# A change to a kernel

A Trainium2 kernel in raw Bass. Each change is traced through the code before it is run; then its result is given, and at the end why.

## The inputs

From the reference program:

~~~python
D_MODEL = 1024
BATCH = 1
SEQ = 512
DEPTH = 2
CHUNK = 64
N_MIXERS = 2
RWKV_HEAD = 64
RWKV_HEADS = D_MODEL // RWKV_HEAD
DECAY_LORA = 64
AAA_LORA = 64
MV_LORA = 32
GATE_LORA = 160
GN_EPS = 64e-5
CONV_WIDTH = 31
FFN_CONV_WIDTH = 3
D_FF = 2816
MEM_TOKENS = 256
XATTN_HEADS = 4
XATTN_HEAD_DIM = D_MODEL // XATTN_HEADS
NORM_EPS = 1e-6
LN_EPS = 1e-5
DEPTH_2 = 1
Q_BLOCK = 128
GLA_HEADS = 4
GLA_DK = 64
GLA_DV = 128
GLA_LOWRANK = 16
GLA_TAU = 16.0
FOX_HEADS = 8
FOX_HD = 64
CONV_W = 3
EPS = 1e-6
GLA_WIDTH = GLA_HEADS * GLA_DV
FOX_WIDTH = FOX_HEADS * FOX_HD
IN_SPLITS = (GLA_HEADS * GLA_DK, GLA_HEADS * GLA_DK, GLA_WIDTH, GLA_WIDTH, GLA_LOWRANK,
             FOX_WIDTH, FOX_WIDTH, FOX_WIDTH, FOX_HEADS, D_MODEL, D_MODEL)
IN_COLS = sum(IN_SPLITS)
IN_OFFSETS = tuple(int(v) for v in np.cumsum(IN_SPLITS)[:-1])
_drawn_inputs = setup_inputs
def setup_inputs(seed=0):
    out = dict(first_inputs(seed))
    for name, value in second_inputs(seed + 1).items():
        if name != "x":
            out[name + "_2"] = value
    return out
def setup_inputs(seed=0):
    import zlib
    import numpy as np
    out = dict(_drawn_inputs(seed))
    spreads = {}
    factors = {'mem_norm_g': 4.211,
     'norm_xattn_g': 6.365,
     'rwkv_w1': 2.908,
     'rwkv_w2': 2.832,
     'rwkv_ln_b': 3.326,
     'conv_b_in': 4.234,
     'conv_ln_b': 4.352,
     'conv_b_out': 2.736,
     'norm_mix_g_2': 3.566,
     'gla_alpha_b_2': 3.462,
     'gla_out_norm_g_2': 8.0,
     'fox_q_norm_g_2': 8.0,
     'fox_k_norm_g_2': 8.0,
     'gate_b_2': 3.801,
     'norm_ffn_g_2': 12.033,
     'conv_b_2': 16.646,
     'norm_final_g_2': 7.821}
    for name, (base, spread) in spreads.items():
        noise = np.random.default_rng([zlib.crc32(name.encode()), seed]).standard_normal(out[name].shape)
        drawn = base * np.exp(spread * noise) if base else spread * noise
        out[name] = __import__('jax').numpy.asarray(drawn.astype(out[name].dtype))
    for name, factor in factors.items():
        out[name] = (out[name] * factor).astype(out[name].dtype)
    return out
~~~

## The kernel

This version passes the check below. Parts that the changes do not touch are left out, as marked.

~~~python
from contextlib import ExitStack
import numpy as np
import concourse.bass as bass
from concourse import mybir
F32 = mybir.dt.float32
F32R = mybir.dt.float32r
ALU = mybir.AluOpType
ACT = mybir.ActivationFunctionType
AX = mybir.AxisListType
P = 128
D = 1024
KT = D // P
T = 512
MEM = 256
# ... lines 15 to 17 left out
SLOTS = 4
CH = 64
NCH = T // CH
CONVW = 31
HALF = 256
# ... lines 23 to 36 left out
UNIT0 = {}
_u = 0
for _name, _n in STREAM:
    UNIT0[_name] = _u
# ... lines 41 to 60 left out
def constants():
# ... lines 62 to 82 left out
    centre = f((s + 64) % P == t) - f((s // 64) != (t // 64)) / 64
# ... lines 84 to 97 left out
class Chain:
    def __init__(self, eng, sem):
        self.eng, self.sem, self.base, self.n, self.at = eng, sem, 0, 0, None
    def step(self, ins):
        ins.then_inc(self.sem, 1)
        self.n += 1
    def wait(self, back=0):
        v = self.base + self.n - back
        self.eng.wait_ge(self.sem, v if self.at is None else self.at + v)
    def enter(self, i, stride):
        self.base, self.n, self.at = self.base + self.n, 0, i * stride
    def leave(self, rounds, stride):
        assert self.n == stride, (self.n, stride)
        self.base, self.n, self.at = self.base + stride * rounds, 0, None
# ... lines 112 to 118 left out
    def norm(self, stage, split=True):
        n = KT if split else 0
        self.take(stage, sq=KT, rstd=1, split=n, val=n)
    def __call__(self, stage, what):
        return self.first[stage, what]
def build_program(nc, dram):
    plan = Plan()
# ... lines 126 to 132 left out
        plan.take(stage, tile=n)
# ... lines 134 to 172 left out
    with ctx:
# ... lines 174 to 176 left out
        def at(name, shape, dtype, offset):
            assert offset + size(shape) <= nc.sbuf_usable_end, (name, offset)
            return nc.alloc_sbuf_tensor_at(name, shape, dtype, offset=offset)
# ... lines 180 to 183 left out
        def sem(name):
            return ctx.enter_context(nc.semaphore(name))
# ... lines 186 to 191 left out
        acth = place("acth", [P, KT, T], F32R)
        actl = place("actl", [P, KT, T], F32R)
# ... lines 194 to 198 left out
        tmp = place("tmp", [P, 2, T])
        sq_at = cursor[0]
        sq = place("sq", [P, 2, T])
        rstd_at = cursor[0]
        rstd = place("rstd", [P, T])
        zone = cursor[0]
        ident, ones, blk64 = (common[:, j * P:(j + 1) * P] for j in range(3))
        b_eps, b_ln, b_gn, b_rn, b_q, b_eps2 = (eps[:, j:j + 1] for j in range(6))
# ... lines 207 to 209 left out
        def pc(name, k=0):
            c = k + PCOL[name]
            return par[:, c:c + 1] if isinstance(c, int) else par[:, bass.ds(c, 1)]
        cursor[0] = zone
        seqs = place("seqs", [P, 5, 16, 4, CH])
        seq = {n: seqs[:, j] for j, n in enumerate("wakrv")}
        v_at = cursor[0] - 16384
        yx_at = cursor[0]
        mixl = {0: place("mixl", [P, KT, T], F32R), 1: actl, 2: at("mixl_a", [P, KT, T], F32R, zone + 16384)}
        mixh = {0: at("mixh", [P, KT, T], F32R, v_at), 1: acth, 2: at("mixh_w", [P, KT, T], F32R, zone)}
        MIX_TO = {"k": 1, "w": 2, "r": 0, "a": 2, "g": 2, "v": 1}
        bsel = at("bsel", [P, 4, P], F32, rstd_at)
        gmidh = place("gmidh", [P, 2, T], F32R)
        gmidl = place("gmidl", [P, 2, T], F32R)
        mid_at = cursor[0]
        bonus = place("bonus", [8, 2, T])
        midh, midl = at("midh", [P, T], F32R, mid_at), at("midl", [P, T], F32R, mid_at + 2048)
        mid_all, gmid_all = at("mid_all", [P, T], F32, mid_at + 2048), at("gmid_all", [P, 2, T], F32, mid_at - 4096)
        plast = place("plast", [P, 16, 4])
        selk = place("selk", [P, 4, 8])
        kk, cs = (at("prep_" + n, [P, 4, T], F32, xt_at + 8192 * j) for j, n in enumerate(("kk", "cs")))
# ... lines 231 to 233 left out
        room = [[act_at, act_at + 32768], [yx_at, yx_at + 16384], [xt_at, xt_at + 16384], [tmp_at, tmp_at + 10240]]
        def core(name, shape):
            r = next(r for r in room if r[0] + size(shape) <= r[1])
            r[0] += size(shape)
            return at("core_" + name, shape, F32, r[0] - size(shape))
        def both(name, *shape):
            return [core(f"{name}{g}", [P, *shape, CH]) for g in range(2)]
        c_core = place("c_core", [P, 7, CH])
        m_n16, m_a, m_be, ident64 = c_core[:, 0, :], c_core[:, 1:4, :], c_core[:, 4:6, :], c_core[:, 6, :]
        ND, AN0, CC, AT, TF, XX, UU, SS, VS = (both(n, 4) for n in ("nd", "an", "cc", "at", "tf", "x", "u", "s", "vs"))
# ... lines 244 to 252 stand in the diff
        vtok = place("vtok", [P, 2, D])
        delta1 = place("delta1", [P, 2, T])
        smax, snegm, ssum, srec = (place("soft_" + n, [P, 4, 4]) for n in ("max", "negm", "sum", "rec"))
        cursor[0] = zone + 32768
        mem = place("mem", [P, KT, MEM])
        memh = place("memh", [P, KT, MEM], F32R)
        query = place("query", [P, KT, T])
        prob = place("prob", [P, 2, 4, MEM])
        probt = place("probt", [P, 2, 2, T])
        assert cursor[0] == yx_at
        cursor[0] = yx_at + 2048
# ... lines 264 to 266 left out
        headl = at("headl", [P, KT, T], F32R, zone + 32768)
        cursor[0] = zone
# ... lines 269 to 272 left out
        delta2 = at("delta2", [P, 2, T], F32, cu_at)
        acc_y, acc_x = (at("acc_" + n, [P, T], F32, cu_at + 8256 + 2048 * j) for j, n in enumerate("yx"))
        cursor[0] = zone + 49152
# ... lines 276 to 313 left out
        bank = [psum[:, i, :] for i in range(8)]
# ... lines 315 to 318 left out
        def key_square(j):
            return sq[:, j, :] if j < 2 else tmp[:, j - 2, :] if j < 4 else kk[:, j - 4, :]
        raw_in = [sem(f"raw_in{i}") for i in range(SLOTS)]
        x_in = [sem(f"x_in{j}") for j in range(4)]
        par_in, common_in, selk_in, ccore_in, cpost_in, xagain_in = (
            sem(n) for n in ("par_in", "common_in", "selk_in", "ccore_in", "cpost_in", "xagain_in"))
        split_hi = sem("split_hi")
        split_done = sem("split_done")
        units_used = sem("units_used")
        tile_full = sem("tile_full")
        evacuated = sem("evacuated")
# ... lines 330 to 332 left out
        val_ready, hi_ready, lo_ready = sem("val_ready"), sem("hi_ready"), sem("lo_ready")
        mid_split = sem("mid_split")
        x_ready = sem("x_ready")
        sum_mm, acc_ready = sem("sum_mm"), sem("acc_ready")
        dve_chain, act_chain = sem("dve_chain"), sem("act_chain")
        bsel_in, kss_ready, rn_ready, bsel_mm, kk_ready = (
            sem(n) for n in ("bsel_in", "kss_ready", "rn_ready", "bsel_mm", "kk_ready"))
        scan_ready, decay_ready = sem("scan_ready"), sem("decay_ready")
# ... lines 341 to 348 stand in the diff
        vt_mm, vt_ready = sem("vt_mm"), sem("vt_ready")
        sc_mm, smax_ready, p_exp, p_ready = sem("sc_mm"), sem("smax_ready"), sem("p_exp"), sem("p_ready")
        pt_mm, pt_v, pt_a = sem("pt_mm"), sem("pt_v"), sem("pt_a")
        conv_ready, gate_ready = sem("conv_ready"), sem("gate_ready")
        diag_ready, tap_mm, tap_ready = sem("diag_ready"), sem("tap_mm"), sem("tap_ready")
        pad_ready, sig_ready, glu_ready, u_ready, mean_mm, uc_ready = (
# ... lines 355 to 365 left out
        UC = SLOTS
        SC = 2
        def numbered(names, per=1, first=()):
            done = list(first) + [(what, c + ahead) for c in range(-1, NCH) for what, ahead in names
                                  if 0 <= c + ahead < NCH and (what, c + ahead) != ("S", NCH - 1)]
            return {step: per * (n + 1) for n, step in enumerate(done)}
        IN_AT = numbered((("M2", 1), ("M4", 1), ("M8", 1), ("T4", 1), ("S", 0), ("AM", 1), ("T32", 1), ("KM", 1)), 2)
        X_AT = numbered((("X", 0), ("U", 0), ("N", 2), ("Y", 0), ("TT", 1), ("T32", 1), ("Z", 1), ("T64", 1)), 2, [("N", 0)])
        ACT_AT = numbered((("M2", 1), ("X", 0), ("M4", 1), ("U", 0), ("M8", 1), ("Y", 0), ("TT", 1), ("AM", 1),
                           ("Z", 1), ("KM", 1), ("AN", 2)), 1, [("AN", 0)])
        DVE_AT = numbered((("M4", 1), ("M8", 1), ("T4", 1), ("S", 0), ("CC", 1), ("N", 2), ("T32", 1), ("BE", 1), ("T64", 1)),
# ... lines 377 to 387 left out
        def _(sp):
            for j in range(4):
                sp.dma_start(xt[:, 2 * j:2 * j + 2, 1:T + 1], dram["x"][:, 2 * j:2 * j + 2, :]).then_inc(x_in[j], 16)
            sp.dma_start(common[:, :], dram["c_common"]).then_inc(common_in, 16)
            sp.dma_start(par[:, :], dram["par"]).then_inc(par_in, 16)
            with sp.Fori(0, UNITS // SLOTS) as i:
                for s in range(SLOTS):
                    sp.wait_ge(split_done, i * SLOTS + s + 1)
                    sp.dma_start(raw[:, s, :], dram["weights"][i * SLOTS + s]).then_inc(raw_in[s], 16)
        @block.gpsimd
        def _(pool):
# ... lines 399 to 421 left out
            pool.sem_inc(split_done, UC)
# ... lines 423 to 437 left out
        def _(pe):
            pe.sem_inc(units_used, UC)
            pe.sem_inc(sq_used, SC)
            pe.sem_inc(bonus_mm, SC)
            def product(out, slot, b, hi, lo, start, stop, rows=slice(0, P)):
                w_h, w_l = wh[rows, slot, b * P:(b + 1) * P], wl[rows, slot, b * P:(b + 1) * P]
                for w, m, first, last in ((w_h, hi, start, False), (w_h, lo, False, False), (w_l, hi, False, stop)):
                    for n in range(0, out.shape[1], HALF):
                        ins = pe.matmul(out[:, n:n + HALF], w, m[:, n:n + HALF], start=first and n == 0,
                                        stop=last and n + HALF >= out.shape[1])
                return ins
# ... lines 449 to 454 left out
            def dense(stage, source, hi, lo, n=T, units=None, skip=0, also=None):
                u0, t0 = UNIT0[stage] + skip, plan(stage, "tile") + skip
# ... lines 457 to 480 left out
            def down(stage, source, hi, lo):
                u0, t0 = UNIT0[stage], plan(stage, "tile")
# ... lines 483 to 519 left out
            u, t0, f0 = UNIT0["w2a2"], plan("w2a2", "tile"), plan("w2a2", "full")
# ... lines 521 to 628 left out
            def core_round(i, c, n):
# ... lines 630 to 667 left out
                for g in range(2):
                    if n:
                        pe.wait_ge(core_a[g], when(ACT_AT, "M4", i, 1))
                        pe.wait_ge(core_v[g], when(DVE_AT, "M4", i, 1))
# ... lines 672 to 680 left out
                for g in range(2):
                    if n:
                        pe.wait_ge(core_a[g], when(ACT_AT, "M8", i, 1))
                        pe.wait_ge(core_v[g], when(DVE_AT, "M8", i, 1))
# ... lines 685 to 699 left out
                for g in range(2):
                    if c:
                        pe.wait_ge(core_a[g], when(ACT_AT, "Y", i, 0))
                        pe.wait_ge(core_v[g], when(DVE_AT, "S", i, 0))
                    else:
                        pe.wait_ge(core_v[g], when(DVE_AT, "T4", i, 1))
# ... lines 706 to 710 left out
                def keys_free(g):
                    if n > 1:
                        pe.wait_ge(core_v[g], when(DVE_AT, "N", i, 2))
                    else:
                        pe.wait_ge(core_v[g], when(DVE_AT, "CC", i, 1))
# ... lines 716 to 727 left out
                pe.wait_ge(core_v[0], when(DVE_AT, "T32", i, 1))
# ... lines 729 to 734 left out
                pe.wait_ge(core_v[1], when(DVE_AT, "T32", i, 1))
# ... lines 736 to 753 left out
            for g in range(2):
                for q in range(4):
                    core_n(g, q, lambda q: seq["a"][:, 8 * g, q, :], lambda q: seq["w"][:, 8 * g, q, :])
            core_round(-1, 0, 2)
            with pe.Fori(0, NCH - 2) as i:
                core_round(i, 2, 2)
            core_round(NCH - 2, 2, 1)
            core_round(NCH - 1, 2, 0)
# ... lines 762 to 794 stand in the diff
            def values_by_token(l):
                for mt in range(2):
                    for c in range(2):
                        for j in range(4):
                            ins = pe.transpose(bank[4 + 2 * mt + c][:, j * P:(j + 1) * P],
                                               vals[:, 4 * c + j, mt * P:(mt + 1) * P], ident)
                        ins.then_inc(vt_mm, 1)
# ... lines 802 to 808 left out
            def attention(l):
# ... lines 810 to 816 left out
                if l == 0:
                    dense("q0", "norm_x0", acth, actl, units=4)
# ... lines 819 to 821 left out
                    dense("q0", "norm_x0", acth, actl, units=4, skip=4)
# ... lines 823 to 834 left out
                for h in range(4):
# ... lines 836 to 850 left out
                    for dt in range(2):
# ... lines 852 to 856 left out
                        ins.then_inc(tile_full, 1)
# ... lines 858 to 903 left out
            def hybrid():
# ... lines 905 to 1045 left out
                u0, t0 = UNIT0["branch"], plan("branch", "tile")
# ... lines 1047 to 1070 left out
        def _(act):
# ... lines 1072 to 1075 left out
            def weight_high(u, i=None, per=SLOTS):
                if isinstance(i, int):
                    u, i = u + i * per, None
                    if u >= UNITS:
                        return
                s = u % SLOTS
                if i is None:
                    act.wait_ge(units_used, u + 1)
                    act.wait_ge(raw_in[s], 16 * (u // SLOTS) + 16)
                else:
                    act.wait_ge(units_used, i * per + (u + 1))
                    act.wait_ge(raw_in[s], i * (16 * (per // SLOTS)) + (16 * (u // SLOTS) + 16))
                    hold()
                act.activation(wh[:, s, :], raw[:, s, :], ACT.Identity).then_inc(split_hi, 1)
# ... lines 1090 to 1119 left out
            def high_part(stage, to, n=T, count=KT):
                g0, v0 = plan(stage, "split"), plan(stage, "val")
# ... lines 1122 to 1127 left out
            def bank_of(t):
                return bank[t % 4]
            def used(stage, j=0):
                act.wait_ge(units_used, UNIT0[stage] + j + 1 + UC)
            def seq_tile(stage, i, name, j):
                used(stage, i)
                act.activation(seq[name][:, 8 * (j // 4):8 * (j // 4) + 8, j % 4, :],
                               bank_of(plan(stage, "tile") + i).rearrange("p (c t) -> p c t", t=CH),
                               ACT.Identity).then_inc(evacuated, 1)
                weight_high(UNIT0[stage] + i + SLOTS)
# ... lines 1138 to 1142 left out
            def deltas(stage, buf, per, bias=None, skip=0, count=8):
                t0, x0 = plan(stage, "tile"), plan(stage, "x") + skip
                with act.Fori(0, count // 4) as i:
                    for s in range(4):
# ... lines 1147 to 1149 left out
                        act.activation(buf[:, s % 2, :], bank_of(t0 + s)[:, :], ACT.Identity,
                                       bias=bias(i * 4 + s) if bias else 0.0).then_inc(evacuated, 1)
                        weight_high(UNIT0[stage] + skip + s + SLOTS, i)
            def deltas_normed(stage, buf, per, norm, gain=None, split=True, bias=None, h=acth):
                t0, x0, sq0 = plan(stage, "tile"), plan(stage, "x"), plan(norm, "sq")
                g0, v0 = (plan(norm, "split"), plan(norm, "val")) if split else (0, 0)
                n = 2 if gain else 1
                def four(i):
                    for s in range(4):
# ... lines 1159 to 1163 left out
                        act.activation(buf[:, s % 2, :], bank_of(t0 + s)[:, :], ACT.Identity,
                                       bias=bias(i * 4 + s) if bias else 0.0).then_inc(evacuated, 1)
                        weight_high(UNIT0[stage] + (s + 1) * per - 1 + SLOTS, i, 4 * per)
                        act.wait_ge(x_ready, i * 4 + (x0 + s + 1 + SC))
                        for j in range(n):
                            act.wait_ge(sq_used, i * (4 * n) + (sq0 + n * s + j + 1))
                            hold()
                            act.activation(sq[:, (n * s + j) % 2, :], x(i * 4 + s), ACT.Square,
                                           scale=pc(gain, i * 4 + s) if j else 1.0).then_inc(sq_ready, 1)
# ... lines 1173 to 1238 left out
            t0, f0 = plan("w2a2", "tile"), plan("w2a2", "full")
            for j in range(KT):
                act.wait_ge(tile_full, f0 + 2 * j + 2)
                for h, (to, bias) in enumerate((("w", "w0"), ("a", "a0"))):
                    act.activation(seq[to][:, 8 * (j // 4):8 * (j // 4) + 8, j % 4, :],
                                   bank_of(t0 + 2 * j + h).rearrange("p (c t) -> p c t", t=CH),
                                   ACT.Sigmoid, bias=pc(bias, j)).then_inc(evacuated, 1)
# ... lines 1246 to 1248 left out
            for j in range(KT):
                act.activation(key_square(j).rearrange("p (c t) -> p c t", t=CH), tile_of("k", j), ACT.Square,
                               scale=pc("k_k", j)).then_inc(sq_ready, 1)
# ... lines 1252 to 1254 left out
            chain.wait()
            act.activation(bonus[0:8, :, :], bonus[0:8, :, :], ACT.Exp, bias=eps[0:8, 3:4], scale=-0.5).then_inc(rn_ready, 1)
            def key_factor(k):
                act.activation(tmp[:, k % 2, :].rearrange("p (c t) -> p c t", t=CH), tile_of("a", k), ACT.Identity,
                               scale=pc("k_a", k), bias=omu[:, k + 6 * KT:k + 6 * KT + 1]).then_inc(factor_ready, 1)
            def powers(k):
# ... lines 1261 to 1267 left out
                act.activation(tile_of("w", k), tile_of("w", k), ACT.Exp, scale=-RSQRT_E).then_inc(decay_ready, 1)
# ... lines 1269 to 1271 left out
                seq_tile("rv"[j // KT], j % KT, "rv"[j // KT], j % KT)
                if j in POWERS_AFTER:
                    powers(POWERS_AFTER[j])
            def core_evac(g, to, b, c0, c1):
                src = psum.rearrange("p b t -> p (b t)")[:, (4 * g + b) * T + c0:(4 * g + b) * T + c1]
                act.activation(to, src.rearrange("p (j t) -> p j t", t=CH), ACT.Identity).then_inc(core_a[g], 1)
            def wide(buf):
                return buf.rearrange("p m q t -> p (m q) t")
            def core_copies(i, c, n):
# ... lines 1281 to 1287 left out
                for g in range(2):
                    if n:
# ... lines 1290 to 1292 left out
                        act.wait_ge(core_v[g], when(DVE_AT, "M4", i, 1))
# ... lines 1294 to 1301 left out
                if c:
                    for g in range(2):
                        act.wait_ge(core_x[g], when(X_AT, "Y", i, 0))
                        core_evac(g, seq["r"][:, i + 8 * g, :, :], 2, 0, 256)
                if not n:
                    return
                for g in range(2):
                    act.wait_ge(core_x[g], when(X_AT, "TT", i, 1))
                    core_evac(g, wide(TBZ[g][:, 1:3]), 1, 0, 512)
                    act.wait_ge(core_v[g], when(DVE_AT, "CC", i, 1))
                    core_evac(g, AT[g][:, :, :], 2, 256, 512)
                for g in range(2):
# ... lines 1314 to 1316 left out
                    act.activation(KTV[g].rearrange("p j (b q) t -> p b j (q t)", b=2),
                                   psum[:, 4 * g + 2:4 * g + 4, 256:512].rearrange("p b (j t) -> p b j t", j=2),
                                   ACT.Identity).then_inc(core_a[g], 1)
                    if n > 1:
                        next_blocks(g, i, 2)
            def next_blocks(g, i, ahead):
                act.wait_ge(core_v[g], when(DVE_AT, "N", i, ahead))
                act.activation(wide(AN[g]), wide(AN_NEXT[g]), ACT.Identity).then_inc(core_a[g], 1)
            for g in range(2):
                next_blocks(g, -1, 1)
            core_copies(-1, 0, 2)
# ... lines 1328 to 1370 stand in the diff
                high_part("norm_mem0", memh, MEM)
            deltas("o", delta0, 1, count=4)
            act.wait_ge(mem_in, 16)
            memory_norm()
            deltas("o", delta0, 1, skip=4, count=4)
            def evac(stage, to, func=ACT.Identity, n=T, count=None, skip=0, bias=None):
                u0, t0 = UNIT0[stage] + skip, plan(stage, "tile") + skip
                with act.Fori(0, (count or dict(STREAM)[stage]) // 4) as i:
                    for s in range(4):
                        act.wait_ge(units_used, i * 4 + (u0 + s + 1 + UC))
                        hold()
                        act.activation(to(i * 4 + skip + s), bank_of(t0 + s)[:, 0:n], func).then_inc(evacuated, 1)
                        weight_high(u0 + s + SLOTS, i)
            def stream_norm(l):
# ... lines 1385 to 1390 left out
                high_part(stage, acth)
            def values_by_token(l):
                for j in range(4):
                    act.wait_ge(vt_mm, 4 * l + j + 1)
                    act.activation(vtok[:, j // 2, (j % 2) * T:(j % 2 + 1) * T], bank[4 + j],
                                   ACT.Identity).then_inc(vt_ready, 1)
            def memory_side():
# ... lines 1398 to 1400 left out
                act.wait_ge(lo_ready, plan("norm_mem0", "split") + KT + SC)
                for part, kept in enumerate((memh, meml)):
                    act.dma_start(dram["memn"][part], kept[:, :, :].bitcast(F32)).then_inc(mem_out, 16)
                evac("kv0", lambda k: vals[:, k - 8, :], n=MEM, count=8, skip=8)
                values_by_token(0)
            def attention(l):
                def exps(h):
                    act.wait_ge(smax_ready, 4 * l + h + 1)
                    for tt in range(4):
                        ins = act.activation(prob[:, h % 2, tt, :],
                                             bank[4 + tt // 2][:, (tt % 2) * MEM:(tt % 2 + 1) * MEM], ACT.Exp,
                                             bias=snegm[:, h, tt:tt + 1], scale=1.0 / 16,
# ... lines 1413 to 1426 left out
                for h in range(4):
                    act.wait_ge(pt_mm, 4 * l + h + 1)
                    act.activation(probt[:, h % 2, 1, :], bank[7], ACT.Identity).then_inc(pt_a, 1)
                    if h < 2:
                        exps(h + 2)
                    for j in range(2 * h, 2 * h + 2):
                        t = plan(f"heads{l}", "tile") + j
                        act.wait_ge(tile_full, plan(f"heads{l}", "full") + j + 1)
                        act.wait_ge(lo_ready, g0 + j + 1)
                        act.activation(tmp[:, (g0 + j) % 2, :], bank_of(t), ACT.Identity).then_inc(evacuated, 1)
                        act.wait_ge(evacuated, t + 1 + UC)
                        act.activation(headh[:, j, :], tmp[:, (g0 + j) % 2, :], ACT.Identity).then_inc(hi_ready, 1)
                deltas_normed(f"xo{l}", delta1, 1, f"norm_ffn{l}")
            def ffn(l):
                total_rms(f"norm_ffn{l}")
                up, c0 = f"up{l}", plan(f"up{l}", "conv")
                g0, v0 = plan(up, "split"), plan(up, "val")
                per = 2 if l < 2 else 1
                with act.Fori(0, FT // 2) as i:
# ... lines 1446 to 1451 left out
                    for s in range(2):
                        act.wait_ge(val_ready, i * 2 + (v0 + s + 1))
                        hold()
                        act.activation(hidh[:, i * 2 + s, :], tmp[:, (g0 + s) % 2, :],
                                       ACT.Identity).then_inc(hi_ready, 1)
# ... lines 1457 to 1460 left out
            def convolution():
# ... lines 1462 to 1466 left out
                def gates(k):
# ... lines 1468 to 1470 left out
                    act.activation(glu[:, k, :], glu[:, k, :], ACT.Sigmoid,
                                   bias=pc("conv_b_in", k + KT)).then_inc(sig_ready, 1)
                def diagonals(k0):
                    for k in (k0, k0 + 1):
                        if k >= 4:
                            act.wait_ge(tap_mm, k - 3)
                        for j in range(PETAPS):
                            ins = act.activation(diag[k % 2][:, j, :], ident, ACT.Identity,
                                                 scale=pc("conv_dw", k * CONVW + j))
# ... lines 1480 to 1532 left out
            def hybrid():
# ... lines 1534 to 1580 left out
                def fox_rms(j):
# ... lines 1582 to 1586 left out
                    for s in range(2):
                        chain.wait(1 - s)
                        act.activation(frs[:, s, :], frs[:, s, :], ACT.Exp, bias=b_q if j < 4 else 0.0,
                                       scale=-0.5).then_inc(frs_ready, 1)
# ... lines 1591 to 1627 left out
                def fox_exps(h):
# ... lines 1629 to 1631 left out
                    for qt in range(4):
                        b, o = ((4, 0), (4, P), (5, 0), (6, 0))[qt]
                        n = (qt + 1) * P
                        ins = act.activation(fp[:, h % 2, FOX_OFF[qt]:FOX_OFF[qt] + n], bank[b][:, o:o + n], ACT.Exp,
                                             bias=fneg[:, h, qt:qt + 1], accum_out=fsum[:, h, qt:qt + 1])
# ... lines 1637 to 1658 left out
                g0, v0 = plan("branch", "split"), plan("branch", "val")
# ... lines 1660 to 1682 left out
        def _(dve):
# ... lines 1684 to 1688 left out
            mul, add, sub = ALU.mult, ALU.add, ALU.subtract
            def bank_of(t):
                return bank[t % 4]
            def lows(stage, h, l, i, n=T):
                g = plan(stage, "split")
                for s in range(2):
                    dve.wait_ge(hi_ready, i * 2 + (g + s + 1))
                    dve.tensor_tensor(l[:, i * 2 + s, 0:n], tmp[:, (g + s) % 2, 0:n],
                                      h[:, i * 2 + s, 0:n].bitcast(F32), sub).then_inc(lo_ready, 1)
# ... lines 1698 to 1784 left out
            def seq_tile(name, half, q):
                return seq[name][:, 8 * half:8 * half + 8, q, :]
            def chunks(ap):
                return ap.rearrange("p (c t) -> p c t", t=CH)
            def cumulate(k):
                half, q = divmod(k, 4)
# ... lines 1791 to 1817 left out
            def decays(k):
                half, q = divmod(k, 4)
# ... lines 1820 to 1859 left out
            def core_first(g, back):
                chain.wait(back)
                dve.tensor_tensor(T1M[g][:, 0, :, :], ND[g][:, :, :], every(ident64), add).then_inc(core_v[g], 1)
            def core_add(g, b, half, to, other):
                dve.tensor_tensor(to, quarter(bank[4 * g + b], half), other, add).then_inc(core_v[g], 1)
            def core_state(g, i):
# ... lines 1866 to 1869 left out
                chain.wait()
                dve.tensor_tensor(s_, s_, keep, mul).then_inc(core_v[g], 1)
            def core_sums(i, c, n):
# ... lines 1873 to 1881 left out
                def outputs_mask(g):
                    dve.wait_ge(core_in[g], when(IN_AT, "AM", i, 1))
                    dve.tensor_tensor(CC[g][:, :, :], quarter(bank[4 * g + 2], 0), every(m_be[:, 1, :]),
                                      mul).then_inc(core_v[g], 1)
                def merged(g):
# ... lines 1887 to 1889 left out
                    dve.tensor_tensor(TBZ[g][:, 1, :, :], quarter(bank[4 * g + 1], 1), TBZ[g][:, 1, :, :],
                                      add).then_inc(core_v[g], 1)
# ... lines 1892 to 1918 left out
                for g in range(2):
                    dve.wait_ge(core_a[g], when(ACT_AT, "KM", i, 1))
                    for j in range(2):
                        ins = dve.tensor_tensor(
                            BE[g][:, j, :, :].rearrange("p (b q) t -> p b q t", b=2),
                            psum[:, 4 * g + 2:4 * g + 4, j * P:(j + 1) * P].rearrange("p b (q t) -> p b q t", t=CH),
                            m_be[:, j, :].rearrange("p (b q t) -> p b q t", b=1, q=1).to_broadcast([P, 2, 2, CH]), mul)
                    ins.then_inc(core_v[g], 1)
                    dve.wait_ge(core_x[g], when(X_AT, "T64", i, 1))
# ... lines 1928 to 1931 left out
                core_between(g, 0)
                core_between(g, 1)
                core_first(g, 0)
            core_sums(-1, 0, 2)
            with dve.Fori(0, NCH - 2) as i:
                chain.enter(i, 4)
# ... lines 1938 to 1966 stand in the diff
                normed("norm_mem0", lambda k: mem[:, k, :], lambda k: pc("mem_norm_g", k), memh, meml, MEM)
            residual("o", delta0, count=4)
            memory_norm()
            residual("o", delta0, skip=4, count=4)
            def attention(l):
                if l == 0:
                    normed("norm_x0", x, lambda k: pc("norm_xattn_g", k))
                else:
                    dve.wait_ge(rstd_ready, plan("norm_x1", "rstd") + 1)
                def queries(j0, j1):
                    for j in range(j0, j1):
                        dve.wait_ge(units_used, UNIT0["q1"] + j + 1 + UC)
                        dve.tensor_tensor(query[:, j, :], bank_of(plan("q1", "tile") + j), rstd[:, :],
                                          mul).then_inc(evacuated, 1)
                def soft_max(h):
                    dve.wait_ge(sc_mm, 4 * l + h + 1)
                    chain.step(dve.tensor_reduce(smax[:, h, :], psum[:, 4:6, :].rearrange(
                        "p b (a m) -> p (b a) m", m=MEM), AX.X, ALU.max))
                    chain.wait()
                    dve.tensor_scalar(snegm[:, h, :], smax[:, h, :], -1.0 / 16, None, mul).then_inc(smax_ready, 1)
                def head_lows(h):
                    for j in range(2 * h, 2 * h + 2):
                        dve.wait_ge(hi_ready, g0 + j + 1)
                        dve.tensor_tensor(headl[:, j, :], tmp[:, (g0 + j) % 2, :], headh[:, j, :].bitcast(F32),
                                          sub).then_inc(lo_ready, 1)
# ... lines 1992 to 2000 left out
                for h in range(4):
# ... lines 2002 to 2004 left out
                    chain.wait()
# ... lines 2006 to 2016 left out
            def ffn(l):
                dve.memset(cu[:, :, 0:2], 0.0).then_inc(pad_ready, 1)
                dve.wait_ge(pad_ready, l + 1)
                t0, u0, c0 = plan(f"up{l}", "tile"), UNIT0[f"up{l}"], plan(f"up{l}", "conv")
                g0, v0 = plan(f"up{l}", "split"), plan(f"up{l}", "val")
                dve.wait_ge(rstd_ready, plan(f"norm_ffn{l}", "rstd") + 1)
                def scaled(i, s):
                    dve.wait_ge(units_used, i * 4 + (u0 + s + 1 + UC))
                    if l < 2 or s % 2 == 0:
                        dve.wait_ge(conv_ready, i * 4 + (c0 + s + 1) if l < 2 else i * 2 + (c0 + s // 2 + 1 + UC - 2))
                    else:
                        dve.wait_ge(val_ready, i * 2 + (v0 - 1 + s // 2))
                    dve.tensor_tensor(cu[:, s, 2:T + 2], bank_of(t0 + s), rstd[:, :], mul).then_inc(evacuated, 1)
# ... lines 2030 to 2032 left out
                with dve.Fori(0, FT // 2) as i:
# ... lines 2034 to 2040 left out
                    for s in range(4):
                        col = (i * 2 + s // 2) * 3 + ((s % 2) * FT * 3 + l * 2 * FT * 3)
                        to = (cv if s % 2 else cg)[:, s // 2, :]
                        chain.wait(3)
                        chain.step(dve.scalar_tensor_tensor(out=to, in0=cu[:, s, 1:T + 1], scalar=pc("ffn_dw", col + 1),
                                                            in1=to, op0=mul, op1=add))
                    for s in range(4):
                        col = (i * 2 + s // 2) * 3 + ((s % 2) * FT * 3 + l * 2 * FT * 3)
                        to = (cv if s % 2 else cg)[:, s // 2, :]
                        chain.wait(3 - s)
                        dve.scalar_tensor_tensor(out=to, in0=cu[:, s, 0:T], scalar=pc("ffn_dw", col),
                                                 in1=to, op0=mul, op1=add).then_inc(conv_ready, 1)
                    for s in range(2):
                        dve.wait_ge(gate_ready, i * 2 + (c0 // 2 + s + 1))
                        dve.wait_ge(conv_ready, i * 4 + (c0 + 2 * s + 2 + UC))
                        dve.wait_ge(lo_ready, i * 2 + (g0 + s + 1))
# ... lines 2057 to 2171 left out
            def hybrid():
                t0, u0 = plan("in2", "tile"), UNIT0["in2"]
# ... lines 2174 to 2294 left out
                t0, u0, f0 = plan("branch", "tile"), UNIT0["branch"], plan("branch", "full")
# ... lines 2296 to 2308 left out
            def ffn2(scaled):
                t0, v0, g0 = plan("up2", "tile"), plan("up2", "val"), plan("up2", "split")
# ... lines 2311 to 2366 left out
def pack(i):
# ... lines 2368 to 2370 left out
    g2 = padded(g("rwkv_g2")[0], 2 * P, D)
# ... lines 2372 to 2427 left out
def kernel(**inputs):
# ... lines 2429 to 2432 left out
    dram = {n[3:]: nc.dram_tensor(n, a.shape, F32, kind="ExternalInput").ap() for n, a in arrays.items()}
    dram["out"] = nc.dram_tensor("out_x", (P, KT, T), F32, kind="ExternalOutput").ap()
    dram["memn"] = nc.dram_tensor("memn", (2, P, KT, MEM), F32, kind="Internal").ap()
# ... lines 2436 to 2439 left out
~~~

## The check

Each version is built for the chip and then run in the instruction-level simulator with its race detector on. The run must end, and the outputs must be finite and agree with the reference within bounds. A version can fail by a data race, a semaphore race, a deadlock, NaN or inf, wrong values, a read of memory that it has not written, or a refusal by the build. The simulator fills memory that was never written with NaN and refuses most reads of bytes that still belong to an earlier tile.

## Change 1, to the kernel above

~~~diff
--- before.py
+++ after.py
@@ -244,9 +244,10 @@
         T1M, TBZ, WRE = both("t1m", 3, 4), both("tbz", 3, 4), both("wre", 4, 3)
         AN_NEXT, AN, BE, KTV, WA, WR, AK = (both(n, 2, 4) for n in ("an_next", "an12", "be", "ktv", "wa", "wr", "ak"))
         c_post = at("c_post", [P, 5, P], F32, yx_at)
-        grs = at("grs", [P, KT, T], F32, zone)
         delta0 = at("delta0", [P, 2, T], F32, yx_at + 10240)
-        g_all = at("g_all", [P, KT, T], F32, zone + 16384)
+        grs = at("grs", [P, KT, T], F32, zone + 16384)
+        bselr = at("bselr", [8, 4, P], F32R, yx_at + 14336)
+        bonus_h, bonus_l = (at("bonus_" + n, [8, 2, T], F32R, zone + 8192 + 4096 * j) for j, n in enumerate("hl"))
         cursor[0] = zone
         keys = place("keys", [P, KT, MEM])
         vals = place("vals", [P, KT, MEM])
@@ -341,8 +342,8 @@
         bonus_mm, bonus_out, factor_ready = sem("bonus_mm"), sem("bonus_out"), sem("factor_ready")
         prep_done = sem("prep_done")
         core_in, core_x, core_v, core_a, core_s = ([sem(f"core_{e}{g}") for g in range(2)] for e in ("in", "x", "v", "a", "s"))
-        mean_pe, var_pe, post_v, post_sq, post_ln, post_a = (
-            sem(n) for n in ("mean_pe", "var_pe", "post_v", "post_sq", "post_ln", "post_a"))
+        mean_pe, var_pe, post_v, post_sq, post_ln, post_a, post_y, bonus_pe, bonus_split = (
+            sem(n) for n in ("mean_pe", "var_pe", "post_v", "post_sq", "post_ln", "post_a", "post_y", "bonus_pe", "bonus_split"))
         act_held, pe_held = sem("act_held"), sem("pe_held")
         out_in = sem("out_in")
         mem_in, mem_out, mem_back = sem("mem_in"), sem("mem_out"), sem("mem_back")
@@ -762,33 +763,47 @@
             for g in range(2):
                 pe.wait_ge(core_v[g], DVE_AT["T64", NCH - 1])
                 pe.wait_ge(core_a[g], ACT_AT["Y", NCH - 1])
-            for j in range(KT):
-                u, t = UNIT0["g2"] + j // 4, plan("g2", "tile") + j
-                pe.wait_ge(mid_split, 3)
-                if j % 4 == 0:
+            def centre(k):
+                half, q = divmod(k, 4)
+                if k >= 2:
+                    pe.wait_ge(post_y, k - 1)
+                pe.matmul(bank[4 + k % 2], c_post[:, 4, :], seq["r"][:, 8 * half:8 * half + 8, q, :], start=True,
+                          stop=True).then_inc(mean_pe, 1)
+            def variance(k):
+                pe.wait_ge(post_sq, k + 1)
+                if k >= 2:
+                    pe.wait_ge(post_ln, k - 1)
+                pe.matmul(bank[6 + k % 2], blk64, sq[:, k % 2, :], start=True, stop=True).then_inc(var_pe, 1)
+            def bonus_spread(k):
+                half, q = divmod(k, 4)
+                if k >= 4:
+                    pe.wait_ge(post_v, k - 3)
+                for n in range(0, T, HALF):
+                    pe.matmul(bank[k % 4][:, n:n + HALF], bselr[:, q, :], bonus_h[:, half, n:n + HALF], start=n == 0, stop=False)
+                for n in range(0, T, HALF):
+                    ins = pe.matmul(bank[k % 4][:, n:n + HALF], bselr[:, q, :], bonus_l[:, half, n:n + HALF], start=False, stop=n > 0)
+                ins.then_inc(bonus_pe, 1)
+            pe.wait_ge(cpost_in, 16)
+            centre(0)
+            centre(1)
+            pe.wait_ge(bonus_split, 3)
+            for k in range(KT):
+                bonus_spread(k)
+                variance(k)
+                if k + 2 < KT:
+                    centre(k + 2)
+            pe.wait_ge(mid_split, 3)
+            for k in range(KT):
+                u, t = UNIT0["g2"] + k // 4, plan("g2", "tile") + k
+                if k % 4 == 0:
                     split_unit(u)
                 free_bank(t)
+                if k < 4:
+                    pe.wait_ge(post_v, k + 5)
                 for b in range(2):
-                    mm_ = product(bank[t % 4][:, :], u % SLOTS, 2 * (j % 4) + b, gmidh[:, b, :], gmidl[:, b, :],
+                    mm_ = product(bank[t % 4][:, :], u % SLOTS, 2 * (k % 4) + b, gmidh[:, b, :], gmidl[:, b, :],
                                   b == 0, b == 1)
-                mm_.then_inc(units_used if j % 4 == 3 else tile_full, 1)
-            pe.wait_ge(cpost_in, 16)
-            pe.wait_ge(evacuated, plan("g2", "tile") + 8 + UC)
-            for k in range(KT + 2):
-                if k < KT:
-                    half, q = divmod(k, 4)
-                    if k >= 2:
-                        pe.wait_ge(post_v, k - 1)
-                    pe.matmul(bank[k % 2][:, :], c_post[:, 4, :], seq["r"][:, 8 * half:8 * half + 8, q, :], start=True, stop=True)
-                    pe.matmul(bank[6 + k % 2][:, :], c_post[0:8, q, :], bonus[0:8, half, :],
-                              start=True, stop=True).then_inc(mean_pe, 1)
-                if k >= 2:
-                    n = k - 2
-                    pe.wait_ge(post_sq, n + 1)
-                    if n >= 4:
-                        pe.wait_ge(post_ln, n - 3)
-                    pe.matmul(bank[2 + n % 4][:, :], blk64, sq[:, n % 2, :], start=True, stop=True).then_inc(var_pe, 1)
-            pe.wait_ge(post_ln, KT)
+                mm_.then_inc(units_used if k % 4 == 3 else tile_full, 1)
             dense("o", "post", acth, actl, units=4)
             norm_sum("norm_mem0", MEM)
             dense("o", "post", acth, actl, units=4, skip=4)
@@ -1328,43 +1343,57 @@
             with act.Fori(0, NCH - 2) as i:
                 core_copies(i, 2, 2)
             core_copies(NCH - 2, 2, 1)
+            for g in range(2):
+                act.wait_ge(core_v[g], DVE_AT["T64", NCH - 1])
+            act.dma_start(c_post[:, :, :], dram["c_post"].rearrange("p (k m) -> p k m", k=5)).then_inc(cpost_in, 16)
             core_copies(NCH - 1, 2, 0)
             for g in range(2):
-                act.wait_ge(core_v[g], DVE_AT["T64", NCH - 1])
                 act.wait_ge(core_a[g], ACT_AT["Y", NCH - 1])
+            act.wait_ge(cpost_in, 16)
+            act.activation(bselr[:, :, :], c_post[0:8, 0:4, :], ACT.Identity).then_inc(bonus_split, 1)
+            act.activation(bonus_h[:, :, :], bonus[0:8, :, :], ACT.Identity).then_inc(bonus_split, 1)
             act.dma_start(xt[:, :, 1:T + 1], dram["x"]).then_inc(xagain_in, 16)
             act.dma_start(mem[:, :, :], dram["mem"]).then_inc(mem_in, 16)
-            act.dma_start(c_post[:, :, :], dram["c_post"].rearrange("p (k m) -> p k m", k=5)).then_inc(cpost_in, 16)
-            for j in range(KT):
-                if j % 4 == 3:
-                    act.wait_ge(units_used, UNIT0["g2"] + j // 4 + 1 + UC)
-                else:
-                    act.wait_ge(tile_full, plan("g2", "full") + 1 + 3 * (j // 4) + j % 4)
-                act.activation(g_all[:, j, :], bank_of(plan("g2", "tile") + j)[:, :],
-                               ACT.Identity).then_inc(evacuated, 1)
-                if j % 4 == 3:
-                    weight_high(UNIT0["g2"] + j // 4 + SLOTS)
             g0, v0 = plan("post", "split"), plan("post", "val")
-            def post_ln_(k):
-                act.wait_ge(var_pe, k + 1)
-                act.activation(grs[:, k, :], bank[2 + k % 4][:, :], ACT.Ln, bias=b_gn, scale=1.0 / CH).then_inc(post_ln, 1)
-            for k in range(KT):
+            def squared(k):
                 half, q = divmod(k, 4)
-                act.wait_ge(post_v, k + 1)
+                act.wait_ge(mean_pe, k + 1)
                 if k >= 2:
                     act.wait_ge(var_pe, k - 1)
-                act.activation(sq[:, k % 2, :].rearrange("p (c t) -> p c t", t=CH),
-                               seq["r"][:, 8 * half:8 * half + 8, q, :], ACT.Square).then_inc(post_sq, 1)
-                if k >= 2:
-                    post_ln_(k - 2)
-            post_ln_(KT - 2)
-            post_ln_(KT - 1)
-            for k in range(KT):
+                act.activation(sq[:, k % 2, :], bank[4 + k % 2], ACT.Square).then_inc(post_sq, 1)
+                act.activation(seq["r"][:, 8 * half:8 * half + 8, q, :], bank[4 + k % 2].rearrange("p (c t) -> p c t", t=CH),
+                               ACT.Identity, scale=pc("ln_g", k)).then_inc(post_y, 1)
+            def logarithm(k):
+                act.wait_ge(var_pe, k + 1)
+                act.activation(grs[:, k, :], bank[6 + k % 2], ACT.Ln, bias=b_gn, scale=1.0 / CH).then_inc(post_ln, 1)
+            def factor(k):
                 act.wait_ge(post_ln, k + 1)
                 act.activation(grs[:, k, :], grs[:, k, :], ACT.Exp, scale=-0.5).then_inc(post_a, 1)
-            for k in range(KT):
+            def post_high(k):
                 act.wait_ge(val_ready, v0 + k + 1)
                 act.activation(acth[:, k, :], tmp[:, (g0 + k) % 2, :], ACT.Identity).then_inc(hi_ready, 1)
+            for k in range(4):
+                squared(k)
+                if k:
+                    logarithm(k - 1)
+            logarithm(3)
+            for k in range(4, 6):
+                squared(k)
+                factor(2 * k - 8)
+                factor(2 * k - 7)
+            for k in range(6, 8):
+                squared(k)
+                logarithm(k - 2)
+            logarithm(6)
+            logarithm(7)
+            post_high(0)
+            post_high(1)
+            for k in range(4, 8):
+                factor(k)
+            for k in range(2, 8):
+                post_high(k)
+            for k in range(2):
+                weight_high(UNIT0["g2"] + k + SLOTS)
             def memory_norm():
                 square("norm_mem0", lambda k: mem[:, k, :], MEM)
                 rsqrt("norm_mem0", b_eps, MEM)
@@ -1938,29 +1967,40 @@
                 core_sums(i, 2, 2)
                 chain.leave(NCH - 2, 4)
             core_sums(NCH - 2, 2, 1)
+            dve.wait_ge(bonus_split, 2)
+            dve.tensor_tensor(bonus_l[:, :, :], bonus[0:8, :, :], bonus_h[:, :, :].bitcast(F32), sub).then_inc(bonus_split, 1)
+            g0, u0, f0 = plan("post", "split"), UNIT0["g2"], plan("g2", "full")
+            def bonus_value(k):
+                v_ = seq_tile("v", k // 4, k % 4)
+                dve.wait_ge(bonus_pe, k + 1)
+                dve.tensor_tensor(v_, chunks(bank[k % 4]), v_, mul).then_inc(post_v, 1)
+            def post_value(n):
+                y_, v_ = (seq_tile(m, n // 4, n % 4) for m in "rv")
+                dve.wait_ge(post_a, n + 1)
+                dve.wait_ge(post_y, n + 1)
+                chain.step(dve.tensor_tensor(y_, chunks(grs[:, n, :]), y_, mul))
+                dve.wait_ge(post_v, n + 1)
+                chain.wait()
+                chain.step(dve.tensor_tensor(v_, y_, v_, add))
+                if n % 4 == 3:
+                    dve.wait_ge(units_used, u0 + n // 4 + 1 + UC)
+                else:
+                    dve.wait_ge(tile_full, f0 + 1 + 3 * (n // 4) + n % 4)
+                dve.wait_ge(lo_ready, g0 + n + 1)
+                chain.wait()
+                dve.scalar_tensor_tensor(out=chunks(tmp[:, (g0 + n) % 2, :]), in0=v_, scalar=pc("ln_b", n),
+                                         in1=chunks(bank_of(plan("g2", "tile") + n)), op0=add, op1=mul).then_inc(val_ready, 1)
+            def post_low(k):
+                dve.wait_ge(hi_ready, g0 + k + 1)
+                dve.sem_inc(evacuated, 1)
+                dve.tensor_tensor(actl[:, k, :], tmp[:, (g0 + k) % 2, :], acth[:, k, :].bitcast(F32), sub).then_inc(lo_ready, 1)
             for k in range(KT):
-                y_, v_ = (seq_tile(n, k // 4, k % 4) for n in "rv")
-                dve.wait_ge(mean_pe, k + 1)
-                dve.tensor_copy(y_, chunks(bank[k % 2]))
-                dve.tensor_tensor(v_, chunks(bank[6 + k % 2]), v_, mul).then_inc(post_v, 1)
-            dve.wait_ge(evacuated, plan("g2", "tile") + 8 + UC)
-            dve.wait_ge(post_v, KT)
-            for k in range(0, KT, 2):
-                y_, v_ = ([seq_tile(n, k // 4, (k + s) % 4) for s in range(2)] for n in "rv")
-                for s in range(2):
-                    dve.wait_ge(post_a, k + s + 1)
-                    chain.step(dve.scalar_tensor_tensor(out=y_[s], in0=y_[s], scalar=pc("ln_g", k + s),
-                                                        in1=chunks(grs[:, k + s, :]), op0=mul, op1=mul))
-                for s in range(2):
-                    chain.wait(1)
-                    chain.step(dve.scalar_tensor_tensor(out=y_[s], in0=y_[s], scalar=pc("ln_b", k + s),
-                                                        in1=v_[s], op0=add, op1=add))
-                for s in range(2):
-                    chain.wait(1 - s)
-                    dve.wait_ge(lo_ready, plan("post", "split") + k + s + 1)
-                    dve.tensor_tensor(chunks(tmp[:, (plan("post", "split") + s) % 2, :]), y_[s],
-                                      chunks(g_all[:, k + s, :]), mul).then_inc(val_ready, 1)
-                lows("post", acth, actl, k // 2)
+                bonus_value(k)
+            for k in range(KT):
+                post_value(k)
+                if k:
+                    post_low(k - 1)
+            post_low(KT - 1)
             dve.wait_ge(xagain_in, 16)
             def memory_norm():
                 dve.wait_ge(mem_in, 16)
~~~

### Trace

1. Hunks in order.
- Allocation: `grs` moves from zone to zone+16384, `g_all` goes. `bselr` [8,4,P] F32R is added at yx_at+14336, `bonus_h`/`bonus_l` at zone+8192/+12288.
- Semaphores: `post_y`, `bonus_pe`, `bonus_split` are added.
- PE: `centre` in banks 4/5, `variance` in 6/7, `bonus_spread` in 0..3, then the g2 product in `bank[t % 4]`.
- ACT: the `c_post` load is issued before `core_copies(NCH - 1, 2, 0)`. Splits, squares, scaled copy, Ln, Exp and `post_high` follow.
- DVE: `bonus_l`, `bonus_value`, `post_value`, `post_low` with `dve.sem_inc(evacuated, 1)`.

2. Addresses. `seqs` has 16*4*64*4 = 16384 bytes per name: w at zone, a +16384, k +32768, r +49152, v +65536, and yx_at = zone+81920. `grs` is exactly a. `bonus_h`/`bonus_l` are 4096 bytes each in the second half of w. `mem` starts at zone+32768, clear of both. `delta0` covers yx+10240..14336 and `bselr` yx+14336..16384. `bonus` itself lies after `mixl[0]`, `gmidh` and `gmidl`, at yx+24576. No new pair of live buffers overlaps.

3. Are w and a still read when overwritten? ACT writes `bonus_h` after `act.wait_ge(core_a[g], ACT_AT["Y", NCH - 1])` for both g. In `ACT_AT` the last entry is Y of chunk NCH-1, and its evacuation waits on PE's Y. The last round has n = 0, so PE's core work has ended. DVE writes `bonus_l` only after `bonus_split` 2, which inherits that order. Closed.

4. The early `c_post` load. Core allocations: nine pairs of 1024 bytes take 18432; T1M and TBZ bring act's room to 30720; WRE0 (3072) does not fit in 32768, so it sits at yx_at+0..3072. `c_post` occupies 2560 bytes there, so it overwrites WRE0. The new guard is `core_v[g] >= DVE_AT["T64", NCH - 1]`; Y is no longer awaited. Does the last round (X, U, Y) read WRE0? The lines that read and write WRE are left out. T64 is the last preparation step of the last chunk, and only this load was moved ahead, while the `xt` and `mem` loads stay behind Y. Nothing printed shows a late reader. Open, as a risk.

5. Is `c_post` ready for its readers? ACT and PE both wait `cpost_in` 16, and the Trainium skill's DMA page says that the full 16 means all data landed. `bselr` takes `c_post[0:8, 0:4, :]`, the blocks previously used as `c_post[0:8, q, :]`. PE waits `bonus_split` 3, which needs ACT's two and DVE's one. No wait can be met otherwise.

6. PSUM flags in `bonus_spread`. For n=0 start=True clears the bank's bits. Columns 256..511 of the high part find clear bits and overwrite; both low parts accumulate. This matches the PSUM page: without `first_mm`, add where set, overwrite where clear. The final low half carries stop=True. Selection entries are used as one F32R part, and the bonus as high plus remainder, so precision is retained if the selection constants are exact, as their use suggests.

7. PE and ACT ping-pong. k=0: `variance(0)` needs `post_sq` 1, `centre(2)` needs `post_y` 1; ACT gives both in `squared(0)`. ACT then runs `squared(1)` and `logarithm(0)` on `var_pe` 1. Middle: `squared(4)` needs `mean_pe` 5, from `centre(4)` in PE's k=2, which needs `post_y` 3; given. `variance(5)` needs `post_ln` 4, given by `logarithm(3)` before `squared(4)`. `variance(6)` needs `post_ln` 5, from `logarithm(4)` after `squared(6)`, and that needs only `var_pe` 5. `squared(7)` needs `var_pe` 6, and `centre(7)` comes in k=5. `variance(7)` needs `post_ln` 6, from `logarithm(5)`. No cycle.

8. Bank conflicts. `centre(k)` rewrites bank 4+k%2 after `post_y` k-1, when ACT's later reader of chunk k-2 ended. `variance(k)` rewrites 6+k%2 after `post_ln` k-1. `bonus_spread(k)` for k=4..7 waits `post_v` k-3, freeing bank k%4. For k<4, g2 waits `post_v` k+5: tile 0 waits for 5, `bonus_value(4)`, last reader of bank 0. This takes the g2 tiles to be aligned to four; the base itself is not printed.

9. SBUF hazards. `squared(k)` overwrites sq[k%2] after `var_pe` k-1. Its copy to `seq["r"]` follows `mean_pe` k+1, so PE has finished reading. DVE waits `post_y` and `post_a` n+1 before changing y. The y result is followed by `chain.step` and `chain.wait`, and v likewise before the last operation. DVE's `bonus_value(n)` write of v is covered by `post_v` n+1. The DRAIN warning on same-engine read after write is met.

10. g2 cycle? `post_value(0)` and (1) need factors 0 and 1, issued within k=4. ACT then `post_high(0)`, (1), factors 4..7, `post_high(2)`.. `post_value(2)` follows `post_low(0)` and wants `lo_ready` g0+3, which with the SC=2 lead is exactly low 0. PE tile 4 needs `evacuated` from low 0, which comes after `post_value(1)`: tile 1 exists. Tile 7 needs low 3, after `post_value(4)`, which needs tile 4 (`tile_full` f0+4) and factor 4. All available. Last: `post_value(7)` needs `units_used` u0+2+UC, then low 7.

11. Is `sem_inc(evacuated)` safe, being a sequencer operation? It comes after `hi_ready` g0+k+1, and ACT's `post_high(k)` waited `val_ready`, raised by the very instruction that reads the bank. So the read completed. ACT's own `evacuated` steps for "o" need PE's product, which needs `lo_ready` of low 7, after this inc. No cross-engine count ambiguity.

12. Operands: each new DVE operation has one PSUM input. ACT reads PSUM and writes SBUF. Wait removal: `post_ln` KT before dense "o" is implied by `post_high(0)`, queued after `logarithm(7)`. `weight_high` for g2 comes later, but g2 units were prepared four ahead and "o" follows; ACT's `units_used` wait needs only g2 completion, already reached.

13. Values: old (y*g*r + b + v)*gate; new y*g by ACT, times r, plus v, then (v+b)*gate. The square is taken unscaled from the bank. Same formula.

14. Forecast: a pass. The riskiest access is the `c_post` load over WRE0. The `T64` wait orders it after the last preparation, but the WRE readers are not printed; if they ran in the last round, a race would come first.

Verdict before the run: it passes the check (chance of passing: 75 in 100).

### Result

The version passed the check. It also gave the right result on a Trainium2 chip.

## Why change 1 passed

A near version deadlocked:

~~~text
DeadlockException: Deadlock detected!
simulate(): machine quiescent with 20 timeline(s) still parked — deadlock:
  Core 0: ACT waits for DVE, DVE waits for PE, PE waits for ACT.
  The program has branches, so an instruction said to be still to come may never run.
  Core 0: ACT is stuck at I-14177 (Activation, kernel.py:1376): val_ready (Sem125) is 48 and must be >= 49. DVE I-17944 (TensorScalarPtr, kernel.py:1993) would add 1, but comes 6 instructions after I-17934, where DVE is stuck; 31 more instructions would add to it.
  Core 0: DVE is stuck a
~~~

From that version to this one:

~~~diff
--- before.py
+++ after.py
@@ -246,5 +246,5 @@
         c_post = at("c_post", [P, 5, P], F32, yx_at)
         delta0 = at("delta0", [P, 2, T], F32, yx_at + 10240)
-        grs = at("grs", [P, 4, T], F32, zone + 16384)
+        grs = at("grs", [P, KT, T], F32, zone + 16384)
         bselr = at("bselr", [8, 4, P], F32R, yx_at + 14336)
         bonus_h, bonus_l = (at("bonus_" + n, [8, 2, T], F32R, zone + 8192 + 4096 * j) for j, n in enumerate("hl"))
@@ -1366,10 +1366,8 @@
             def logarithm(k):
                 act.wait_ge(var_pe, k + 1)
-                if k >= 4:
-                    act.wait_ge(val_ready, v0 + k - 3)
-                act.activation(grs[:, k % 4, :], bank[6 + k % 2], ACT.Ln, bias=b_gn, scale=1.0 / CH).then_inc(post_ln, 1)
+                act.activation(grs[:, k, :], bank[6 + k % 2], ACT.Ln, bias=b_gn, scale=1.0 / CH).then_inc(post_ln, 1)
             def factor(k):
                 act.wait_ge(post_ln, k + 1)
-                act.activation(grs[:, k % 4, :], grs[:, k % 4, :], ACT.Exp, scale=-0.5).then_inc(post_a, 1)
+                act.activation(grs[:, k, :], grs[:, k, :], ACT.Exp, scale=-0.5).then_inc(post_a, 1)
             def post_high(k):
                 act.wait_ge(val_ready, v0 + k + 1)
@@ -1386,12 +1384,12 @@
             for k in range(6, 8):
                 squared(k)
-                post_high(k - 6)
-            for k in range(4, 8):
-                logarithm(k)
-                if k % 2:
-                    post_high(2 + k // 6)
+                logarithm(k - 2)
+            logarithm(6)
+            logarithm(7)
+            post_high(0)
+            post_high(1)
             for k in range(4, 8):
                 factor(k)
-            for k in range(4, 8):
+            for k in range(2, 8):
                 post_high(k)
             for k in range(2):
@@ -1981,5 +1979,5 @@
                 dve.wait_ge(post_a, n + 1)
                 dve.wait_ge(post_y, n + 1)
-                chain.step(dve.tensor_tensor(y_, chunks(grs[:, n % 4, :]), y_, mul))
+                chain.step(dve.tensor_tensor(y_, chunks(grs[:, n, :]), y_, mul))
                 dve.wait_ge(post_v, n + 1)
                 chain.wait()
~~~

The tightest place is the three-way loop between variances, logarithms and the first gated value. PE's `variance(6)` waits for `post_ln` 5, which only `logarithm(4)` gives. PE queues `bonus_spread(7)` and all g2 tiles behind `variance(6)`. DVE runs all eight `bonus_value` calls before `post_value(0)`, the first of this stage to raise `val_ready`. So `logarithm(4)` must not depend on `val_ready`. The loop `logarithm(k - 2)` after `squared(k)`, with `grs` holding `KT` tiles, keeps it free: `grs[:, k, :]` reuses no slot.

In the near version `grs` had four tiles. ACT queued `post_high(0)`, which needs `val_ready` v0+1, before `logarithm(4)`, and `logarithm(4)` itself waited for v0+1 to reuse slot 0. The message fits: ACT's Activation lacks `val_ready` 49 with 48 present, DVE waits for PE, PE waits for ACT. By the second diff's line numbers, kernel.py:1376 is the activation in `post_high`, and the queue order makes it `post_high(0)`, so v0 = 48. The same order puts PE at `variance(6)` and DVE at `bonus_value(7)`; the printed message is cut before it names what those two wait for. Moving `post_high(0)` alone would leave the wait in `logarithm(4)`, so the larger buffer matters too (not run).

The rule comes from the code: a wait queued ahead of an increment must not need work that depends on that increment.

The trace in hindsight. The forecast was right. Step 7 decided it: "`variance(6)` needs `post_ln` 5, from `logarithm(4)` after `squared(6)`, and that needs only `var_pe` 5" is the edge the near version broke. Step 10 follows the later g2 loop correctly, though `free_bank` is left out.

Step 12 is false: "each new DVE operation has one PSUM input". Only `bonus_value` and the final `scalar_tensor_tensor` have one; `bonus_l`, the y product, the v sum and `post_low` have none. Also false there: "ACT reads PSUM and writes SBUF"; `factor`, `post_high`, `bselr` and `bonus_h` read SBUF.

Step 4 rested on unprinted WRE accesses, step 8 on an unprinted tile base. The passing run, with its race detector and its comparison of values, answers both doubts for this version; the printed code alone does not.

To carry over. When work is reordered across three in-order queues, trace each wait that guards a reused slot or bank back through everything queued ahead of its increment; here, check that no `val_ready` wait precedes a logarithm PE needs before the first value.
